# A change to a kernel

A Trainium2 kernel in Tile for eight cores. Each change is traced through the code before it is run; then its result is given, and at the end why.

## The inputs

From the reference program:

~~~python
D_MODEL = 1024
BATCH = 1
SEQ = 1024
DEPTH = 2
GRID_W = 64
CTX_LEN = 256
HEAD_DIM = 64
N_HEADS_TOTAL = D_MODEL // HEAD_DIM
A_HEADS = N_HEADS_TOTAL // 2
A_KV_HEADS = A_HEADS // 4
A_REP = A_HEADS // A_KV_HEADS
B_HEADS = N_HEADS_TOTAL // 4
C_HEADS = N_HEADS_TOTAL // 4
DIFF_DIM = HEAD_DIM // 2
WIN_H_MAX = 8
WIN_W = 16
Q_BLOCK = 128
FFN_DIM = ((8 * D_MODEL // 3 + 127) // 128) * 128
ROPE_THETA = 10000.0
EPS = 1e-6
IN_SIZES = (A_HEADS * HEAD_DIM, A_KV_HEADS * HEAD_DIM, A_KV_HEADS * HEAD_DIM,
            B_HEADS * HEAD_DIM, B_HEADS * HEAD_DIM, B_HEADS * HEAD_DIM,
            C_HEADS * HEAD_DIM, C_HEADS * HEAD_DIM, C_HEADS * HEAD_DIM)
IN_COLS = A_HEADS * HEAD_DIM + 2 * A_KV_HEADS * HEAD_DIM + 3 * B_HEADS * HEAD_DIM + 3 * C_HEADS * HEAD_DIM
kernel_name = "hybrid_gqa_natten_diffattn_convffn_prefix"
_drawn_inputs = setup_float32
def setup_float32(seed: int = 0) -> dict:
    key = jax.random.key(0)
    ks = jax.random.split(key, 26)
    D = D_MODEL
    def nrm(k, shape, s):
        return jax.random.normal(k, shape, jnp.float32) * s
    return {
        "x": nrm(ks[0], (BATCH, SEQ, D), 1.0),
        "c": nrm(ks[1], (BATCH, D), 1.0),
        "ctx": nrm(ks[2], (BATCH, CTX_LEN, D), 1.0),
        "c_ctx": nrm(ks[3], (D,), 1.0),
        "w_ada": nrm(ks[4], (DEPTH, D, 6 * D), 0.5 * D ** -0.5),
        "b_ada": nrm(ks[5], (DEPTH, 6 * D), 0.01),
        "g_norm1": 1.0 + nrm(ks[6], (DEPTH, D), 0.01),
        "w_in": nrm(ks[7], (DEPTH, D, IN_COLS), D ** -0.5),
        "gq_a": 1.0 + nrm(ks[8], (DEPTH, HEAD_DIM), 0.01),
        "gk_a": 1.0 + nrm(ks[9], (DEPTH, HEAD_DIM), 0.01),
        "gq_b": 1.0 + nrm(ks[10], (DEPTH, HEAD_DIM), 0.01),
        "gk_b": 1.0 + nrm(ks[11], (DEPTH, HEAD_DIM), 0.01),
        "rpb_b": nrm(ks[12], (DEPTH, B_HEADS, 2 * WIN_H_MAX - 1, 2 * WIN_W - 1), 0.02),
        "gq_c": 1.0 + nrm(ks[13], (DEPTH, DIFF_DIM), 0.01),
        "gk_c": 1.0 + nrm(ks[14], (DEPTH, DIFF_DIM), 0.01),
        "lambda_q1": nrm(ks[15], (DEPTH, DIFF_DIM), 0.1),
        "lambda_k1": nrm(ks[16], (DEPTH, DIFF_DIM), 0.1),
        "lambda_q2": nrm(ks[17], (DEPTH, DIFF_DIM), 0.1),
        "lambda_k2": nrm(ks[18], (DEPTH, DIFF_DIM), 0.1),
        "g_subln": 1.0 + nrm(ks[19], (DEPTH, 2 * DIFF_DIM), 0.01),
        "w_out": nrm(ks[20], (DEPTH, D, D), D ** -0.5),
        "g_norm2": 1.0 + nrm(ks[21], (DEPTH, D), 0.01),
        "w_up": nrm(ks[22], (DEPTH, D, 2 * FFN_DIM), D ** -0.5),
        "conv_w": nrm(ks[23], (DEPTH, 3, 2 * FFN_DIM), 3 ** -0.5),
        "conv_b": nrm(ks[24], (DEPTH, 2 * FFN_DIM), 0.01),
        "w_down": nrm(ks[25], (DEPTH, FFN_DIM, D), FFN_DIM ** -0.5),
    }
def setup_float32(seed=0):
    import zlib
    import numpy as np
    out = dict(_drawn_inputs(seed))
    spreads = {}
    factors = {'b_ada': 3.761,
     'g_norm1': 8.0,
     'gq_a': 8.0,
     'gk_a': 8.0,
     'gq_b': 8.0,
     'gk_b': 8.0,
     'rpb_b': 30.382,
     'gq_c': 8.0,
     'gk_c': 8.0,
     'lambda_q1': 8.0,
     'lambda_k1': 8.0,
     'lambda_q2': 8.0,
     'lambda_k2': 8.0,
     'g_subln': 42.158,
     'g_norm2': 8.0,
     'conv_b': 8.0}
    for name, (base, spread) in spreads.items():
        noise = np.random.default_rng([zlib.crc32(name.encode()), seed]).standard_normal(out[name].shape)
        drawn = base * np.exp(spread * noise) if base else spread * noise
        out[name] = __import__('jax').numpy.asarray(drawn.astype(out[name].dtype))
    for name, factor in factors.items():
        out[name] = (out[name] * factor).astype(out[name].dtype)
    return out
def setup_inputs():
    return {k: jnp.asarray(v).astype(jnp.bfloat16) for k, v in setup_float32(0).items()}
~~~

## The kernel

This version passes the check below. Parts that the changes do not touch are left out, as marked.

~~~python
import math
import numpy as np
import concourse.bass as bass
from concourse import mybir
BF = mybir.dt.bfloat16
F16 = mybir.dt.float16
F32 = mybir.dt.float32
ACTF = mybir.ActivationFunctionType
ALU = mybir.AluOpType
AX = mybir.AxisListType
ET = mybir.EngineType
GRP = [list(range(8))]
ALL = ("core_a", "core_b", "hbm")
EPS = 1e-6
P = 128
NT = 160
# ... lines 17 to 43 left out
def _mask_table():
    m = np.full((8, 128, 640), -1e30, np.float32)
    for p in range(8):
        r0 = 2 * _win_start(p)
        for q in range(128):
            r, c = 2 * p + q // 64, q % 64
            rs = min(max(r - 4, 0), 8)
            cs = min(max(c - 8, 0), 48)
# ... lines 52 to 59 left out
def kernel(tc, ins, outs):
    nc = tc.nc
    V, S, G, T = nc.vector, nc.scalar, nc.gpsimd, nc.tensor
# ... lines 63 to 81 left out
    with ExitStack() as es:
        cp = es.enter_context(tc.sbuf_pool(name="cst", bufs=1))
        ar = es.enter_context(tc.sbuf_pool(name="ar", bufs=1))
        wk = es.enter_context(tc.sbuf_pool(name="wk", bufs=1))
        pp = es.enter_context(tc.psum_pool(name="ps", bufs=1))
        dr = es.enter_context(tc.tile_pool(name="dr", bufs=1, space=bass.MemoryType.DRAM))
# ... lines 88 to 91 left out
        def aft(a, b):
            tc.add_manual_dep(a.ins, b.ins.name, mybir.DependencyInfo(mybir.DependencyClass.Sync, mybir.DependencyReason.DATA), reason="load order")
        def mm(out, lhsT, rhs, start=True, stop=True):
            return T.matmul(out, lhsT=lhsT, rhs=rhs, start=start, stop=stop)
        def order(a, b):
            tc.add_manual_dep(a.ins, b.ins.name, mybir.DependencyInfo(mybir.DependencyClass.NoSync, mybir.DependencyReason.DATA), reason="table order")
        LNEXP = "natural_log_exp_and_others"
        last_exp = [None]
        epst = cp.tile([P, 1], F32, name="epst")
        V.memset(epst[:], EPS)
        rowA = cp.tile([28, 128], BF, name="rowA")
        rowB = cp.tile([44, 128], BF, name="rowB")
        cbft = cp.tile([P, 384], BF, name="cbft")
        c16t = cp.tile([P, 1280], F16, name="c16t")
        nc.sync.dma_start(out=rowA[0:8], in_=ins["c"][0, :].rearrange("(k f) -> k f", f=128))
# ... lines 107 to 115 stand in the diff
        cin = ar.tile([32, 1024], BF, name="cin", offset=67584)
        nc.sync.dma_start(out=cin[:], in_=ins["ctx"][0])
        nc.scalar.dma_start(out=c16t[:], in_=d_c16[:, :])
        tload = S.preload_act_table_set(LNEXP)
        for nm, r, n in (("g_norm1", 0, 16), ("g_norm2", 16, 16)):
            nc.gpsimd.dma_start(out=rowB[r:r + n], in_=ins[nm][:, :].rearrange("l (k f) -> (l k) f", f=128))
        GR = {}
        r = 32
        for nm, d in (("gq_a", 64), ("gk_a", 64), ("gq_b", 64), ("gk_b", 64), ("gq_c", 32), ("gk_c", 32)):
            GR[nm] = r
            n = 128 // d
            nc.gpsimd.dma_start(out=rowB[r:r + 2].rearrange("p (j d) -> p j d", d=d), in_=ins[nm][:, :].unsqueeze(1).to_broadcast([2, n, d]))
            r += 2
        WIN = {"ckv": (1792, 512, 0), "akv": (512, 256, 8192), "cq": (1536, 256, 12288), "bkv": (1024, 512, 16384),
               "qa": (0, 512, 24576), "bq": (768, 256, 32768)}
        def load_win(l, w, names, after=None):
            for nm in names:
                c0, n, off = WIN[nm]
                w[nm] = ar.tile([P, 8, n], BF, name="win_%s%d" % (nm, l), offset=off)
                d = nc.sync.dma_start(out=w[nm][:], in_=ins["w_in"][l, :, c0:c0 + n].rearrange("(k p) n -> p k n", p=P))
                if after is not None:
                    aft(d, after)
        win = {}
        pid = nc.sync.partition_id()
        rope = cp.tile([P, 4, NT], F32, name="rope")
        nc.sync.dma_start(out=rope[:], in_=d_rope[bass.ds(pid, 1)].rearrange("o p a t -> (o p) a t"))
        ident16 = c16t[:, 0:128]
        b64, b32 = c16t[:, 128:256], c16t[:, 256:384]
        identb, onesb, flipb = cbft[:, 0:128], cbft[:, 128:256], cbft[:, 256:384]
        def sel(i, b):
            o = 384 + i * 224 + b * 32
            return c16t[:, o:o + 96]
        ones32 = cp.tile([P, 128], F32, name="ones32")
        G.memset(ones32[:], 1.0)
        mp64 = [cp.tile([P, 4, 65], F16, name="mp64_%d" % i) for i in range(2)]
        mp96 = [cp.tile([P, 4, 97], F16, name="mp96_%d" % i) for i in range(2)]
        mpx64 = cp.tile([P, 3, 65], F16, name="mpx64")
# ... lines 153 to 171 stand in the diff
        T.transpose(tp[:, 0:28], rowA[:], identb[0:28, 0:28])
        V.tensor_copy(vecA[:], tp[:, 0:28])
        xT = cp.tile([P, 8, NT], F32, name="xT")
        for hf in range(2):
            tp = pp.tile([P, 4, 256], BF, name="tpx", tag="t", bufs=6)
            for k in range(4):
                kk = hf * 4 + k
                T.transpose(tp[:, k, 0:128], xin[:, kk * 128:(kk + 1) * 128], identb)
                T.transpose(tp[:, k, 128:160], cin[:, kk * 128:(kk + 1) * 128], identb[0:32, 0:32])
            S.copy(xT[:, hf * 4:hf * 4 + 4, :], tp[:, :, 0:160])
        sc0 = cp.tile([P, 16], F32, name="sc0")
        se = cp.tile([P, 16], F32, name="se")
        S.activation(se[:], vecA[:, 0:16], ACTF.Exp, scale=-1.0)
# ... lines 185 to 191 left out
        mods = []
        def modulation(l):
            ps = pt("psm")
            for j in range(6):
                for k in range(8):
                    mm(ps[:, j * 4:j * 4 + 4], wada[l][:, k, j * 128:(j + 1) * 128], mv[:, k, :], k == 0, k == 7)
            pm = cp.tile([P, 6, 2], F32, name="pm%d" % l)
            psv = ps[:, 0:24].rearrange("p (j s) -> p j s", s=4)
            pa = cp.tile([P, 6, 2], F32, name="pa%d" % l)
            V.tensor_tensor(pa[:], psv[:, :, 0:2], vecA[:, 16 + 6 * l:22 + 6 * l].unsqueeze(2).to_broadcast([P, 6, 2]), ALU.add)
            V.tensor_tensor(pm[:], psv[:, :, 2:4], pa[:], ALU.add)
            return pm
        def mod_bcast(l, pm):
            mod = cp.tile([P, 8, 12], F32, name="mod%d" % l)
            with tc.collective(replica_groups=GRP, shared_outs=[mod[:]], sems=1) as cc:
                inc = cc.remote_dma_broadcast_einops(mod[:], pm[:].rearrange("p j s -> p (j s)"), remote_sem=cc.sems[0], repeat="R p f -> S p R f")
                cc.wait_inc(cc.sems[0], inc, acquire=[mod[:]])
                tr = cc.triggers[-1]
# ... lines 210 to 216 stand in the diff
        T.transpose(tp[:, 0:44], rowB[:], identb[0:44, 0:44])
        V.tensor_copy(vec[:], tp[:, 0:44])
        for j, (nm, sc) in enumerate((("gq_a", 0.125), ("gk_a", 1.0), ("gq_b", 0.125), ("gk_b", 1.0), ("gq_c", 32 ** -0.5), ("gk_c", 1.0))):
# ... lines 220 to 227 stand in the diff
        nc.gpsimd.dma_start(out=lrow[0:1, 256:384], in_=ins["g_subln"][:, :].rearrange("l d -> (l d)").unsqueeze(0))
        crow = [wk.tile([P, 128], BF, name="crow%d" % i, tag="crow%d" % i) for i in range(3)]
        cwf = ins["conv_w"][:, :, :].rearrange("l a (k f) -> (l a k) f", f=128)
        cbf_ = ins["conv_b"][:, :].rearrange("l (k f) -> (l k) f", f=128)
        nc.gpsimd.dma_start(out=crow[0][:], in_=cwf[0:128])
        nc.gpsimd.dma_start(out=crow[1][:], in_=cwf[128:256])
        nc.gpsimd.dma_start(out=crow[2][0:8], in_=cwf[256:264])
        nc.gpsimd.dma_start(out=crow[2][8:96], in_=cbf_)
        mask = cp.tile([P, 640], BF, name="mask")
        d = nc.sync.dma_start(out=mask[:], in_=d_mask[bass.ds(pid, 1)].rearrange("o p t -> (o p) t"))
        aft(d, tr0)
        id32 = cp.tile([P, 128], F32, name="id32")
        nc.gpsimd.dma_start(out=id32[:], in_=d_id32[:, :])
        R = dr.tile([4232], BF, name="R")
        zrow = cp.tile([1, 256], BF, name="zrow")
# ... lines 243 to 263 left out
        def late_setup():
# ... lines 265 to 287 left out
        def new_bias(l):
            biases.append(wk.tile([P, 4, 640], BF, name="bias%d" % l, tag="bias"))
        def build_bias(l, h):
# ... lines 291 to 298 left out
        rv = (0xFE40 >> (ppid * 2)) & 3
        MAN = {ET.PE, ET.Activation, ET.DVE, ET.Pool, ET.SP}
        class Norm:
# ... lines 302 to 312 left out
            def square(self, m0, n=1):
                S.activation(self.sq[:, m0:m0 + n, :self.W], xT[:, m0:m0 + n, :self.W], ACTF.Square)
            def summed(self, m):
                mm(self.ps[:, :self.W], onesb, self.sq[:, m, :self.W], m == 0, m == 7)
            def rstd(self):
                W = self.W
# ... lines 319 to 329 left out
            def apply(self, out, ox, oc, lo=None):
                W = self.W
                t = wk.tile([P, 8, NT], F32, name="tn", tag="tn")
# ... lines 333 to 364 left out
        for l in range(2):
            last = l == 1
            W = 128 if last else NT
            li = 0.8 - 0.6 * math.exp(-0.3 * l)
            lo = l == 0
            region = tc.manual_schedule(engines=MAN)
            region.__enter__()
            if nrm is None:
                nrm = Norm(0, 1, NT)
                for m in range(0, 8, 4):
                    nrm.square(m, 4)
                for m in range(8):
                    nrm.summed(m)
                nrm.rstd()
                nrm.scales()
# ... lines 380 to 398 stand in the diff
                    for part in range(2 if uselo else 1):
# ... lines 400 to 406 stand in the diff
                    S.activation(self.sq[:, 0:n, :Wn], self.pv[:, 0:n, :Wn], ACTF.Square, scale=1.0 / 16)
                def stat(self):
                    n, Wn = self.n, self.Wn
                    self.sv = pt("ss")[:, 0:480].rearrange("p (n t) -> p n t", t=NT)
                    mm(self.sv[:, 0:n, :Wn], self.blk, self.sq[:, 0:n, :Wn])
                    rs = self.rs = wk.tile([P, 3, NT], F32, name="rsh", tag="rsh", bufs=2)
                    S.activation(rs[:, 0:n, :Wn], self.sv[:, 0:n, :Wn], ACTF.Ln, bias=epst[:])
                    S.activation(rs[:, 0:n, :Wn], rs[:, 0:n, :Wn], ACTF.Exp, scale=-0.5)
                def rope(self, j0, n, g, which):
                    Wn = self.Wn
                    qn = wk.tile([P, 3, NT], F32, name="qn", tag="qn", bufs=2)
                    V.scalar_tensor_tensor(out=qn[:, 0:n, :Wn], in0=self.pv[:, j0:j0 + n, :Wn], scalar=g, in1=self.rs[:, j0:j0 + n, :Wn], op0=ALU.mult, op1=ALU.mult)
                    shf = wk.tile([P, 3, NT], F32, name="shf", tag="shf", bufs=2)
                    V.stream_shuffle(out=shf[:, 0:n, :Wn], in_=qn[:, 0:n, :Wn], mask=[i ^ 1 for i in range(32)])
                    t2 = wk.tile([P, 3, NT], F32, name="t2", tag="t2", bufs=2)
                    G.tensor_tensor(t2[:, 0:n, :Wn], shf[:, 0:n, :Wn], rope[:, which + 1, :Wn].unsqueeze(1).to_broadcast([P, n, Wn]), ALU.mult)
                    V.tensor_tensor(qn[:, 0:n, :Wn], qn[:, 0:n, :Wn], rope[:, which, :Wn].unsqueeze(1).to_broadcast([P, n, Wn]), ALU.mult)
                    return qn, t2
                def do_A(self, j0, n, g, dest, head0, between=None):
                    Wn = self.Wn
                    qn, t2 = self.rope(j0, n, g, 0)
                    if between is not None:
                        between()
                    for par in range(2):
                        sl = slice(64 * par, 64 * par + 64)
                        V.tensor_tensor(dest[0:64, head0 + par:head0 + 2 * n:2, :Wn], qn[sl, 0:n, :Wn], t2[sl, 0:n, :Wn], ALU.add)
                def do_B(self, j0, n, g, dest, head0):
                    Wn = self.Wn
                    for par in range(2):
                        sl = slice(64 * par, 64 * par + 64)
                        V.scalar_tensor_tensor(out=dest[0:64, head0 + par:head0 + 2 * n:2, :Wn], in0=self.pv[sl, j0:j0 + n, :Wn], scalar=g[sl], in1=self.rs[sl, j0:j0 + n, :Wn], op0=ALU.mult, op1=ALU.mult)
                def do_C1(self, g):
                    Wn = self.Wn
                    qn, t2 = self.rope(0, 2, g, 2)
                    V.tensor_tensor(qn[:, 0:2, :Wn], qn[:, 0:2, :Wn], t2[:, 0:2, :Wn], ALU.add)
                    hi = self.hi = wk.tile([P, 2, NT], F16, name="chi", tag="chi", bufs=2)
                    S.copy(hi[:, :, :Wn], qn[:, 0:2, :Wn])
                    lw = self.lw = wk.tile([P, 2, NT], F16, name="clo", tag="clo", bufs=2)
                    V.tensor_tensor(lw[:, :, :Wn], qn[:, 0:2, :Wn], hi[:, :, :Wn], ALU.subtract)
                def do_C2(self, dest, hb, lb):
                    Wn = self.Wn
                    for m0, n in ((0, 3), (3, 3), (6, 2)):
                        ps = pt("psc")
                        for m in range(m0, m0 + n):
                            c0 = (m - m0) * NT
                            mm(ps[0:96, c0:c0 + Wn], sel(m % 4, hb), self.hi[:, m // 4, :Wn], True, False)
                            mm(ps[0:96, c0:c0 + Wn], sel(m % 4, lb), self.lw[:, m // 4, :Wn], False, True)
                        src = ps[0:96, 0:480].rearrange("p (n t) -> p n t", t=NT)[:, 0:n, :Wn]
                        if m0 == 3:
                            V.tensor_copy(dest[0:96, m0:m0 + n, :Wn], src)
                        else:
                            S.copy(dest[0:96, m0:m0 + n, :Wn], src)
            def vproj(vt, a, b, np_, part):
                ps = pt("pv")
                if part == 0:
                    for (w, cs, c0, n) in ((win["akv"], 128, 0, 128), (win["bkv"], 256, 128, 256)):
                        for k in range(8):
                            mm(ps[0:np_, c0:c0 + n], h16[:, k, a:b], w[:, k, cs:cs + n], k == 0, k == 7)
                    S.copy(vt[0:np_, 0:6, 0:64], ps[0:np_, 0:384].rearrange("p (n d) -> p n d", d=64))
                else:
                    for k in range(8):
# ... lines 468 to 506 stand in the diff
            def load_wu(ci):
                t = ar.tile([P, 8, 512], BF, name="wu%d_%d" % (l, ci), offset=WUOFF[ci % 4])
# ... lines 509 to 529 stand in the diff
                src = ins["w_out"][l].rearrange("(a s h f) n -> s f a h n", a=2, s=2, h=4)[s]
# ... lines 531 to 538 stand in the diff
            O16 = wk.tile([P, 8 * NT], F16, name="O16", tag="sq8")[:, 0:1024].rearrange("p (k s d) -> p k s d", k=8, s=2)
            oc = wk.tile([P, 4, 64], F32, name="oc", tag="oc")
            xA = kABx[:].rearrange("p h r t -> p h (r t)")
            xC = kCx[:].rearrange("p h r t -> p h (r t)")
            def subln(ocv, dst):
                sq = wk.tile([P, 4, 64], F32, name="sqo", tag="sqo")
                n = ocv.shape[1]
                G.tensor_tensor(sq[:, 0:n], ocv, ocv, ALU.mult)
                rr = wk.tile([P, 4], F32, name="rr", tag="rr")
                V.tensor_reduce(out=rr[:, 0:n], in_=sq[:, 0:n], axis=AX.X, op=ALU.add)
                S.activation(rr[:, 0:n], rr[:, 0:n], ACTF.Ln, scale=1.0 / 64, bias=epst[:])
                S.activation(rr[:, 0:n], rr[:, 0:n], ACTF.Exp, scale=-0.5)
                G.tensor_tensor(sq[:, 0:n], ocv, rr[:, 0:n].unsqueeze(2).to_broadcast([P, n, 64]), ALU.mult)
                G.tensor_tensor(dst, sq[:, 0:n], gsubs[l][:].unsqueeze(1).to_broadcast([P, n, 64]), ALU.mult)
            class Quad:
# ... lines 554 to 559 stand in the diff
                    self.nkx = 5 if ty == "B" else 8
                    self.nk = self.nkx + 2
                    self.mp = (mp96 if ty == "C" else mp64)[idx % 2]
                    self.pts = {}
                    self.nM = 4
                def kidx(self, u):
                    return {"A": self.g, "B": 2 + u, "C": 4 * self.g + u}[self.ty]
                def kt_ap(self, u, kt):
# ... lines 568 to 577 stand in the diff
                        if self.ty == "B":
                            return vr[:, bass.ds(rv + kt, 1), blk * 66:blk * 66 + 65].rearrange("p o t -> p (o t)")
                        return vr[:, kt, blk * 66:blk * 66 + 65]
                    return vct[:, kt - self.nkx, blk * 66:blk * 66 + 65]
                def M(self, u):
                    D, ty, Kr = self.D, self.ty, self.Kr
# ... lines 584 to 610 stand in the diff
                        V.tensor_reduce(out=self.mp[:, :, D], in_=nm[:, :, 0:n], axis=AX.X, op=ALU.min)
                def Mfin(self):
                    D = self.D
                    mr = pt("mr")
                    for u in range(4):
                        mm(mr[0:D + 1, u * 128:(u + 1) * 128], self.mp[:, u, :], ident16)
                    S.copy(self.Q[D:D + 1, self.q0:self.q0 + 4, 0:128], mr[D:D + 1, :].rearrange("p (u t) -> p u t", u=4))
                def E(self, kt):
# ... lines 619 to 629 stand in the diff
                    S.activation(pe[:], st[:], ACTF.Exp)
                    self.pts[kt] = pe
                def PV(self, kt):
                    if kt == 0:
                        self.o = po("o")
                    for u in range(4):
                        mm(self.o[:, u * 66:u * 66 + 65], self.pts[kt][:, u * 128:(u + 1) * 128], self.v_ap(u, kt), kt == 0 and u == 0, kt == self.nk - 1 and u == 3)
                def N(self):
                    ty, g = self.ty, self.g
                    ov = self.o[:, 0:264].rearrange("p (u d) -> p u d", d=66)
                    rc = wk.tile([P, 4], F32, name="rc", tag="rc", bufs=2)
                    V.reciprocal(rc[:], ov[:, :, 64])
                    if ty != "C":
                        dst = O16[:, 0:4, g, :] if ty == "A" else O16[:, 4:8, 0, :]
# ... lines 644 to 651 left out
            class CtxQuad:
                def __init__(self):
# ... lines 654 to 657 left out
                    self.O16c = wk.tile([P, 4, 64], F16, name="O16c", tag="O16c")
# ... lines 659 to 679 left out
                def Mfin(self):
                    mr = pt("mrc")
                    for j in range(3):
                        mm(mr[0:65, j * 128:(j + 1) * 128], mpx64[:, j, :], ident16)
                    S.copy(QA[64:65, :, 128:160], mr[64:65, 0:256].rearrange("p (u t) -> p u t", t=32))
                    S.copy(QB[64:65, :, 128:160], mr[64:65, 256:384].rearrange("p (u t) -> p u t", t=32))
                    mr = pt("mrd")
                    for j in range(2):
                        mm(mr[0:97, j * 128:(j + 1) * 128], mpx96[:, j, :], ident16)
                    for j in range(2):
                        S.copy(QC[96:97, j:8:2, 128:160], mr[96:97, j * 128:(j + 1) * 128].rearrange("p (u t) -> p u t", t=32))
                def E(self, set_):
                    st = pt("stc")
# ... lines 693 to 707 stand in the diff
                        self.o = po("ocx")
                    o, pc = self.o, self.pc
                    for h in range(1 if set_ < 2 else 4):
                        for c in range(2):
                            if set_ < 2:
                                mm(o[:, set_ * 66:set_ * 66 + 65], pc[:, set_, c, :], vct[:, c, set_ * 66:set_ * 66 + 65], c == 0, c == 1)
                            else:
                                blk = (2 + h) if set_ == 2 else (6 + h)
                                mm(o[32 * h:32 * h + 32, set_ * 66:set_ * 66 + 65], pc[:, set_, c, 32 * h:32 * h + 32], vct[:, c, blk * 66:blk * 66 + 65], c == 0, c == 1)
                def N(self):
                    ov = self.o[:, 0:330].rearrange("p (u d) -> p u d", d=66)
                    rc = wk.tile([P, 5], F32, name="rcx", tag="rcx")
                    V.reciprocal(rc[:], ov[:, :, 64])
                    V.tensor_scalar(rc[:, 4:5], rc[:, 4:5], lams[l][:], None, op0=ALU.mult)
                    V.tensor_tensor(self.O16c[:, 0:3, :], ov[:, 0:3, 0:64], rc[:, 0:3].unsqueeze(2).to_broadcast([P, 3, 64]), ALU.mult)
                    ot = wk.tile([P, 4, 64], F32, name="otc", tag="ot", bufs=2)
                    V.tensor_tensor(ot[:, 0:2], ov[:, 3:5, 0:64], rc[:, 3:5].unsqueeze(2).to_broadcast([P, 2, 64]), ALU.mult)
                    occ = wk.tile([P, 1, 64], F32, name="occ", tag="occ")
                    G.tensor_tensor(occ[:], ot[:, 0:1], ot[:, 1:2], ALU.subtract)
                    subln(occ[:], self.O16c[:, 3:4, :])
            OT = wk.tile([P, 8, NT], F16, name="OT", tag="hlo")
            def out_half(hf):
                tp = pp.tile([P, 4, 128], F16, name="tpo", tag="t", bufs=6)
                for k in range(4):
                    T.transpose(tp[:, k, :], O16[:, 4 * hf + k].rearrange("p s d -> p (s d)"), ident16)
                (S.copy if hf else V.tensor_copy)(OT[:, 4 * hf:4 * hf + 4, 0:128], tp[:])
            def out_ctx(O16c):
                tp = pp.tile([P, 2, 128], F16, name="tpoc", tag="t", bufs=6)
# ... lines 736 to 764 stand in the diff
            for qi, q in enumerate(quads):
                for u in range(q.nM):
                    at(start - 13 + 2 * u, q.M, u)
                at(start - 3, q.Mfin)
                for kt in range(q.nk):
                    at(start + kt, q.E, kt)
                    at(start + kt + LAG, q.PV, kt)
# ... lines 772 to 783 stand in the diff
                d = nc.sync.dma_start(out=wd[:, k0:k0 + n, :], in_=ins["w_down"][l, k0 * 128:(k0 + n) * 128, :].rearrange("(k p) n -> p k n", p=P))
            load_wd(0, 7)
            W2 = 130 if last else 164
            mod = mods[l]
            def resid(ps, m, chunk, cx):
                V.scalar_tensor_tensor(out=xT[:, m, 0:128], in0=ps[:, 0:128], scalar=mod[:, 8 * chunk + m, 0:1], in1=xT[:, m, 0:128], op0=ALU.mult, op1=ALU.add)
                if not last:
                    V.scalar_tensor_tensor(out=xT[:, m, 128:160], in0=ps[:, cx:cx + 32], scalar=mod[:, 8 * chunk + m, 1:2], in1=xT[:, m, 128:160], op0=ALU.mult, op1=ALU.add)
            big = [pt("pwo") for _ in range(4)]
            psm = [big[m // 2][:, (m % 2) * 160:(m % 2) * 160 + 160] for m in range(8)]
            for m in range(8):
                for k in range(4):
                    mm(psm[m][:, :W], wo[:, k, m * 128:(m + 1) * 128], OT[:, k, :W], k == 0 and m % 2 == 0, False)
            out_half(1)
            nrm = Norm(l, 2, W)
# ... lines 799 to 816 left out
            cc = hcol[1]
            inc = cc.remote_dma_broadcast_einops(halv, hm[:].rearrange("p k c -> p (k c)"), remote_sem=cc.sems[0], repeat="R p f -> S p R f")
            cc.wait_inc(cc.sems[0], inc, acquire=[halv])
# ... lines 820 to 838 left out
            if not last:
                win = {}
            for ci in range(11):
# ... lines 842 to 860 left out
                if last and ci in (1, 2, 3, 4):
                    hf = ci % 2
# ... lines 863 to 903 left out
            else:
                every = [ar.tile([P, 8, 256], BF, name="every%d" % c, offset=8192 + 4096 * c) for c in range(4)]
                with tc.collective(replica_groups=GRP, shared_outs=[e[:] for e in every], sems=4) as cc:
                    for c in range(4):
                        cs = slice(c * 256, c * 256 + 256)
# ... lines 909 to 915 left out
                        inc = cc.remote_dma_broadcast_einops(every[c][:], om[:], remote_sem=cc.sems[c], repeat="R p f -> S p R f")
                        cc.wait_inc(cc.sems[c], inc, acquire=[every[c][:]])
# ... lines 918 to 923 left out
~~~

## The check

Each version is built for the chip and then run in the instruction-level simulator with its race detector on. The run must end, and the outputs must be finite and agree with the reference within bounds. A version can fail by a data race, a semaphore race, a deadlock, NaN or inf, wrong values, a read of memory that it has not written, or a refusal by the build. The simulator fills memory that was never written with NaN and refuses most reads of bytes that still belong to an earlier tile. Tile gives a tile its slot at its first write; tiles of one tag take their slots in the order in which the code first writes them, while other ready work may be reordered; a deadlock over slots is found when the kernel is built.

## Change 1, to the kernel above

~~~diff
--- before.py
+++ after.py
@@ -107,9 +107,7 @@
         nc.scalar.dma_start(out=rowA[8:16], in_=ins["c_ctx"][:].rearrange("(k f) -> k f", f=128))
         nc.scalar.dma_start(out=rowA[16:28], in_=ins["b_ada"][:, :].rearrange("l (k f) -> (l k) f", f=128))
         nc.scalar.dma_start(out=cbft[:], in_=d_cbf[:, :])
-        wada = []
-        for l in range(2):
-            wada.append(ar.tile([P, 8, 768], BF, name="wada%d" % l, offset=40960 + 12288 * l))
+        wada = [ar.tile([P, 8, 768], BF, name="wada0", offset=40960)]
         nc.sync.dma_start(out=wada[0][:], in_=ins["w_ada"][0].rearrange("(k p) n -> p k n", p=P))
         xin = ar.tile([P, 1024], BF, name="xin", offset=65536)
         nc.sync.dma_start(out=xin[:], in_=ins["x"][0])
@@ -153,19 +151,20 @@
         mpx96 = cp.tile([P, 2, 97], F16, name="mpx96")
         for t in mp64 + mp96 + [mpx64, mpx96]:
             G.memset(t[:], 0.0)
-        kABm = cp.tile([65, 6, NT], F16, name="kABm")
-        G.memset(kABm[64:65], 1.0)
-        kCm = cp.tile([97, 8, NT], F16, name="kCm")
-        G.memset(kCm[96:97], 1.0)
+        kABm = cp.tile([64, 6, NT], F16, name="kABm")
+        kCm = cp.tile([96, 8, NT], F16, name="kCm")
         vm = cp.tile([P, 10, 66], F16, name="vm")
         G.memset(vm[:], 1.0)
         vcm = cp.tile([32, 10, 66], F16, name="vcm")
         G.memset(vcm[:], 1.0)
         hal = cp.tile([P, 10, 8, 4], F16, name="hal")
         G.memset(hal[:], 0.0)
-        QA = cp.tile([65, 8, NT], F16, name="QA")
-        QB = cp.tile([65, 4, NT], F16, name="QB")
-        QC = cp.tile([97, 8, NT], F16, name="QC")
+        QA = cp.tile([P, 8, NT], F16, name="QA")
+        QB = cp.tile([P, 4, NT], F16, name="QB")
+        QC = cp.tile([P, 8, NT], F16, name="QC")
+        V.memset(QA[64:128], 0.0)
+        V.memset(QB[64:128], 0.0)
+        V.memset(QC[96:128], 0.0)
         vecA = cp.tile([P, 28], F32, name="vecA")
         vec = cp.tile([P, 44], F32, name="vec")
         tp = pp.tile([P, 1024], BF, name="tpv", tag="t", bufs=6)
@@ -210,7 +209,7 @@
             mods.append(mod[:].rearrange("p r (j s) -> p (r j) s", s=2))
             return tr
         tr0 = mod_bcast(0, modulation(0))
-        load_win(0, win, ("ckv", "akv", "bkv", "cq", "qa", "bq"), tr0)
+        load_win(0, win, ("akv", "bkv", "ckv", "qa", "bq", "cq"), tr0)
         gq = {}
         gsc = cp.tile([P, 12], F32, name="gsc")
         tp = pp.tile([P, 1024], BF, name="tpw", tag="t", bufs=6)
@@ -220,8 +219,6 @@
             V.tensor_scalar(gsc[:, 2 * j:2 * j + 2], vec[:, GR[nm]:GR[nm] + 2], sc, None, op0=ALU.mult)
             for l in range(2):
                 gq[nm, l] = gsc[:, 2 * j + l:2 * j + l + 1]
-        d = nc.sync.dma_start(out=wada[1][:], in_=ins["w_ada"][1].rearrange("(k p) n -> p k n", p=P))
-        aft(d, tr0)
         lrow = cp.tile([1, 384], BF, name="lrow")
         for j, nm in enumerate(("lambda_q1", "lambda_k1", "lambda_q2", "lambda_k2")):
             nc.gpsimd.dma_start(out=lrow[0:1, 0:256].rearrange("o (l j d) -> o l j d", l=2, d=32)[:, :, j, :], in_=ins[nm][:, :].unsqueeze(0))
@@ -380,19 +377,21 @@
             h16 = wk.tile([P, 8, 164], F16, name="h16", tag="h16")[:, :, 0:NT]
             hlo = wk.tile([P, 8, NT], F16, name="hlo", tag="hlo") if lo else None
             nrm.apply(h16, 0, 128, hlo)
-            kABr = ar.tile([65, 8, 6, NT], F16, name="kABr%d" % l, offset=40960)
-            kCr = ar.tile([97, 8, 8, NT], F16, name="kCr%d" % l, offset=56320)
+            kABr = ar.tile([P, 8, 6, NT], F16, name="kABr%d" % l, offset=40960)
+            kCr = ar.tile([P, 8, 8, NT], F16, name="kCr%d" % l, offset=56320)
             vr = ar.tile([P, 8, 660], F16, name="vr%d" % l, offset=76800)
             vct = ar.tile([P, 2, 660], F16, name="vct%d" % l, offset=87360)
             vcr = ar.tile([32, 8, 660], F16, name="vcr%d" % l, offset=90016)
-            kABx = ar.tile([65, 6, 8, 32], F16, name="kABx%d" % l, offset=97792)
-            kCx = ar.tile([97, 8, 8, 32], F16, name="kCx%d" % l, offset=100864)
-            kABf = kABr[:].rearrange("p r h t -> p r (h t)")
-            kCf = kCr[:].rearrange("p r h t -> p r (h t)")
+            kABx = ar.tile([P, 6, 8, 32], F16, name="kABx%d" % l, offset=100608)
+            kCx = wk.tile([P, 8, 8, 32], F16, name="kCx%d" % l, tag="tn")
+            V.memset(kABr[64:128], 1.0)
+            kABf = kABr[0:64].rearrange("p r h t -> p r (h t)")
+            kCf = kCr[0:96].rearrange("p r h t -> p r (h t)")
             class Heads:
                 def __init__(self, n, Wn, blk):
                     self.n, self.Wn, self.blk = n, Wn, blk
                     self.pst = pt("hd")
+                    self.first = True
                     self.pv = self.pst[:, 0:480].rearrange("p (n t) -> p n t", t=NT)
                 def proj(self, tiles, uselo=False):
                     Wn = self.Wn
@@ -400,7 +399,8 @@
                         hx = (h16, hlo)[part]
                         for j, (w, cs) in tiles:
                             for k in range(8):
-                                mm(self.pv[:, j, :Wn], w[:, k, cs:cs + 128], hx[:, k, :Wn], j == 0 and k == 0 and part == 0, j == self.n - 1 and k == 7 and part == uselo)
+                                mm(self.pv[:, j, :Wn], w[:, k, cs:cs + 128], hx[:, k, :Wn], self.first, j == self.n - 1 and k == 7 and part == uselo)
+                                self.first = False
                 def square(self):
                     n, Wn = self.n, self.Wn
                     self.sq = wk.tile([P, 3, NT], F16, name="sqh", tag="sqh", bufs=2)
@@ -468,39 +468,31 @@
                         mm(ps[0:np_, 0:256], h16[:, k, a:b], win["ckv"][:, k, 256:512], k == 0, k == 7)
                     S.copy(vt[0:np_, 6:10, 0:64], ps[0:np_, 0:256].rearrange("p (n d) -> p n d", d=64))
             wi = win
-            kc = Heads(2, NT, b32)
-            kc.proj(((0, (wi["ckv"], 0)), (1, (wi["ckv"], 128))), lo)
-            kc.square()
+            gath = tc.collective(replica_groups=GRP, shared_outs=[kABf, kCf, vr[:], vcr[:]], sems=4)
+            gc = gath.__enter__()
+            gw, gtr = [], []
+            def send(o, m):
+                i = len(gw)
+                gw.append((i, gc.remote_dma_broadcast_einops(o, m, remote_sem=gc.sems[i], repeat="R p f -> S p R f"), o))
+                gtr.append(gc.triggers[-1])
             ka = Heads(3, NT, b64)
-            ka.proj(((0, (wi["akv"], 0)),))
-            kc.stat()
-            ka.proj(((1, (wi["bkv"], 0)), (2, (wi["bkv"], 128))))
+            ka.proj(((0, (wi["akv"], 0)), (1, (wi["bkv"], 0)), (2, (wi["bkv"], 128))))
             ka.square()
-            kc.do_C1(gq["gk_c", l])
             vproj(vm, 0, 128, P, 0)
             ka.stat()
             vproj(vm, 0, 128, P, 1)
             ka.do_A(0, 1, gq["gk_a", l], kABm, 0, lambda: ka.do_B(1, 2, gq["gk_b", l], kABm, 2))
-            kc.do_C2(kCm, 3, 4)
+            send(kABf, kABm[:].rearrange("p h t -> p (h t)"))
+            send(vr[:], vm[:].rearrange("p n d -> p (n d)"))
+            V.memset(kCr[96:128], 1.0)
+            kc = Heads(2, NT, b32)
+            kc.proj(((0, (wi["ckv"], 0)), (1, (wi["ckv"], 128))), lo)
+            kc.square()
             vproj(vcm, 128, 160, 32, 0)
-            if l == 0:
-                pm1 = modulation(1)
+            kc.stat()
             vproj(vcm, 128, 160, 32, 1)
-            outs_ = [kABf, kCf, vr[:], vcr[:]]
-            if l == 0:
-                mod1 = cp.tile([P, 8, 12], F32, name="mod1")
-                outs_.append(mod1[:])
-            with tc.collective(replica_groups=GRP, shared_outs=outs_, sems=5) as cc:
-                sends = [(kCf, kCm[:].rearrange("p h t -> p (h t)")), (vr[:], vm[:].rearrange("p n d -> p (n d)")),
-                         (kABf, kABm[:].rearrange("p h t -> p (h t)")), (vcr[:], vcm[:].rearrange("p n d -> p (n d)"))]
-                if l == 0:
-                    sends.append((mod1[:], pm1[:].rearrange("p j s -> p (j s)")))
-                incs = [cc.remote_dma_broadcast_einops(o, m, remote_sem=cc.sems[i], repeat="R p f -> S p R f") for i, (o, m) in enumerate(sends)]
-                for i, (o, m) in enumerate(sends):
-                    cc.wait_inc(cc.sems[i], incs[i], acquire=[o])
-                trig = cc.triggers[3]
-            if l == 0:
-                mods.append(mod1[:].rearrange("p r (j s) -> p (r j) s", s=2))
+            send(vcr[:], vcm[:].rearrange("p n d -> p (n d)"))
+            kc.do_C1(gq["gk_c", l])
             wo = ar.tile([P, 8, 1024], BF, name="wo%d" % l, offset=0)
             wus = {}
             WUOFF = [16384, 24576, 32768, 93184]
@@ -509,21 +501,23 @@
                 for u in range(2):
                     nc.sync.dma_start(out=t[:, :, u * 256:(u + 1) * 256], in_=ins["w_up"][l, :, u * 2816 + ci * 256:u * 2816 + ci * 256 + 256].rearrange("(k p) n -> p k n", p=P))
                 wus[ci] = t
+            q0 = Heads(3, W, b64)
+            q0.proj(((0, (wi["qa"], 0)), (1, (wi["qa"], 128)), (2, (wi["qa"], 256))))
+            q0.square()
+            kc.do_C2(kCm, 3, 4)
+            send(kCf, kCm[:].rearrange("p h t -> p (h t)"))
+            for i, inc, o in gw:
+                gc.wait_inc(gc.sems[i], inc, acquire=[o])
+            gath.__exit__(None, None, None)
+            trig = gtr[-1]
+            q1 = Heads(3, W, b64)
+            q1.proj(((0, (wi["qa"], 384)), (1, (wi["bq"], 0))))
+            q0.stat()
+            q1.proj(((2, (wi["bq"], 128)),))
+            q1.square()
+            q0.do_A(0, 3, gq["gq_a", l], QA, 0)
+            q1.stat()
             qc = Heads(2, W, b32)
-            qc.proj(((0, (wi["cq"], 0)), (1, (wi["cq"], 128))), lo)
-            qc.square()
-            q0 = Heads(3, W, b64)
-            q0.proj(((0, (wi["qa"], 0)),))
-            qc.stat()
-            q0.proj(((1, (wi["qa"], 128)), (2, (wi["qa"], 256))))
-            q0.square()
-            qc.do_C1(gq["gq_c", l])
-            q1 = Heads(3, W, b64)
-            q1.proj(((0, (wi["qa"], 384)),))
-            q0.stat()
-            qc.do_C2(QC, 2, 0)
-            q1.proj(((1, (wi["bq"], 0)), (2, (wi["bq"], 128))))
-            q1.square()
             for q4 in range(4):
                 nc.sync.dma_start(out=vct[32 * q4:32 * q4 + 32], in_=vcr[:, q4:8:4, :])
             for s in range(2):
@@ -531,8 +525,13 @@
                 for a in (0, 1):
                     d = nc.sync.dma_start(out=wo[64 * s:64 * s + 64, 4 * a:4 * a + 4, :], in_=src[:, a])
                     aft(d, trig)
-            for ci in range(3):
-                load_wu(ci)
+            load_wu(0)
+            if l == 0:
+                wada.append(ar.tile([P, 8, 768], BF, name="wada1", offset=28672))
+                nc.sync.dma_start(out=wada[1][:], in_=ins["w_ada"][1].rearrange("(k p) n -> p k n", p=P))
+            else:
+                load_wu(1)
+                load_wu(2)
             halv = hal[:, 1:9].rearrange("p r k c -> p r (k c)")
             new_bias(l)
             bias = biases[l]
@@ -554,6 +553,7 @@
                 def __init__(self, ty, g, idx):
                     self.ty, self.g = ty, g
                     self.D = 96 if ty == "C" else 64
+                    self.R = P
                     self.Kr = kCr if ty == "C" else kABr
                     self.Kx = xC if ty == "C" else xA
                     self.Q, self.q0 = {"A": (QA, 4 * g), "B": (QB, 0), "C": (QC, 4 * g)}[ty]
@@ -568,10 +568,10 @@
                     D = self.D
                     if kt < self.nkx:
                         if self.ty == "B":
-                            return self.Kr[0:65, bass.ds(rv + kt, 1), 2 + u, 0:128].rearrange("p o t -> p (o t)")
-                        return self.Kr[0:D + 1, kt, self.kidx(u), 0:128]
+                            return self.Kr[:, bass.ds(rv + kt, 1), 2 + u, 0:128].rearrange("p o t -> p (o t)")
+                        return self.Kr[:, kt, self.kidx(u), 0:128]
                     c = kt - self.nkx
-                    return self.Kx[0:D + 1, self.kidx(u), c * 128:(c + 1) * 128]
+                    return self.Kx[:, self.kidx(u), c * 128:(c + 1) * 128]
                 def v_ap(self, u, kt):
                     blk = {"A": self.g, "B": 2 + u, "C": 6 + 2 * self.g + u // 2}[self.ty]
                     if kt < self.nkx:
@@ -584,27 +584,27 @@
                     if u == 0:
                         self.nm = wk.tile([P, 4, 3], F32, name="nm", tag="nm", bufs=3)
                     nm = self.nm
-                    qx = self.Q[0:D, self.q0 + u, 0:128]
+                    qx = self.Q[:, self.q0 + u, 0:128]
                     if ty == "B":
                         sx = pt("sx")
                         mm(sx[:], identb, bias[:, u, 0:512], True, False)
-                        mm(sx[:], qx, Kr[0:64, bass.ds(rv, 4), 2 + u, 0:128], False, True)
+                        mm(sx[:], qx, Kr[:, bass.ds(rv, 4), 2 + u, 0:128], False, True)
                         V.tensor_reduce(out=nm[:, u, 0:1], in_=sx[:], axis=AX.X, op=ALU.max, negate=True)
                         sx = pt("sx")
                         mm(sx[:, 0:128], identb, bias[:, u, 512:640], True, False)
-                        mm(sx[:, 0:128], qx, Kr[0:64, bass.ds(rv + 4, 1), 2 + u, 0:128], False, True)
-                        mm(sx[:, 128:384], qx, xA[0:64, 2 + u, :])
+                        mm(sx[:, 0:128], qx, Kr[:, bass.ds(rv + 4, 1), 2 + u, 0:128], False, True)
+                        mm(sx[:, 128:384], qx, xA[:, 2 + u, :])
                         V.tensor_reduce(out=nm[:, u, 1:2], in_=sx[:, 0:384], axis=AX.X, op=ALU.max, negate=True)
                     else:
                         ki = self.kidx(u)
                         for hf in range(2):
                             sx = pt("sx")
-                            mm(sx[:], qx, Kr[0:D, 4 * hf:4 * hf + 4, ki, 0:128])
+                            mm(sx[:], qx, Kr[:, 4 * hf:4 * hf + 4, ki, 0:128])
                             V.tensor_reduce(out=nm[:, u, hf:hf + 1], in_=sx[:], axis=AX.X, op=ALU.max, negate=True)
                         if u % 2 == 1:
                             sc_ = pt("sc")
                             for v in (u - 1, u):
-                                mm(sc_[:, (v % 2) * 256:(v % 2) * 256 + 256], self.Q[0:D, self.q0 + v, 0:128], self.Kx[0:D, self.kidx(v), :])
+                                mm(sc_[:, (v % 2) * 256:(v % 2) * 256 + 256], self.Q[:, self.q0 + v, 0:128], self.Kx[:, self.kidx(v), :])
                             V.tensor_reduce(out=nm[:, u - 1:u + 1, 2], in_=sc_[:].rearrange("p (a b) -> p a b", a=2), axis=AX.X, op=ALU.max, negate=True)
                     if u == 3:
                         n = 2 if ty == "B" else 3
@@ -619,11 +619,11 @@
                     D, Q, q0, ty = self.D, self.Q, self.q0, self.ty
                     st = pt("st")
                     if ty == "A":
-                        mm(st[:], self.kt_ap(0, kt), Q[0:65, q0:q0 + 4, 0:128])
+                        mm(st[:], self.kt_ap(0, kt), Q[:, q0:q0 + 4, 0:128])
                     else:
                         for u in range(4):
                             w = ty == "B" and kt < self.nkx
-                            mm(st[:, u * 128:(u + 1) * 128], self.kt_ap(u, kt), Q[0:D + 1, q0 + u, 0:128], True, not w)
+                            mm(st[:, u * 128:(u + 1) * 128], self.kt_ap(u, kt), Q[:, q0 + u, 0:128], True, not w)
                             if w:
                                 mm(st[:, u * 128:(u + 1) * 128], bias[:, u, kt * 128:(kt + 1) * 128], identb, False, True)
                     pe = wk.tile([P, 512], F16, name="pe", tag="pe", bufs=12)
@@ -693,15 +693,15 @@
                     for c in range(2):
                         rk = slice(128 * c, 128 * c + 128)
                         if set_ < 2:
-                            mm(st[:, c * 128:(c + 1) * 128], xA[0:65, set_, rk], QA[0:65, 4 * set_:4 * set_ + 4, 128:160])
+                            mm(st[:, c * 128:(c + 1) * 128], xA[:, set_, rk], QA[:, 4 * set_:4 * set_ + 4, 128:160])
                         else:
                             for h in range(4):
                                 o_ = st[:, c * 128 + 32 * h:c * 128 + 32 * h + 32]
                                 if set_ == 2:
-                                    mm(o_, xA[0:65, 2 + h, rk], QB[0:65, h, 128:160])
+                                    mm(o_, xA[:, 2 + h, rk], QB[:, h, 128:160])
                                 else:
                                     m = 2 * h + set_ - 3
-                                    mm(o_, xC[0:97, m, rk], QC[0:97, m, 128:160])
+                                    mm(o_, xC[:, m, rk], QC[:, m, 128:160])
                     S.activation(self.pc[:, set_].rearrange("p c t -> p (c t)"), st[:, 0:256], ACTF.Exp)
                 def PV(self, set_):
                     if set_ == 0:
@@ -736,29 +736,48 @@
                 for a in range(2):
                     T.transpose(tp[:, a, :], O16c[:, 2 * a:2 * a + 2].rearrange("p s d -> p (s d)"), ident16)
                 S.copy(OT[:, :, 128:160], tp[:].rearrange("p a (h t) -> p (a h) t", t=32))
-            quads = [Quad("C", 0, 0), Quad("C", 1, 1), Quad("A", 0, 0)]
+            quads = [Quad("A", 0, 0), Quad("A", 1, 1), Quad("B", 0, 0), Quad("C", 0, 0)]
             if not last:
                 cq_ = CtxQuad()
                 quads.append(cq_)
-            quads += [Quad("A", 1, 1), Quad("B", 0, 0)]
+            quads.append(Quad("C", 1, 1))
             events = {}
             def at(pos, f, *a):
                 events.setdefault(pos, []).append((f, a))
             def x_copy(d, s_):
                 G.tensor_copy(d[:].rearrange("p h r t -> p r h t"), s_[:, :, :, 128:160])
-            at(-14, x_copy, kCx, kCr)
-            at(-4, q0.do_A, 0, 3, gq["gq_a", l], QA, 0)
-            at(-2, x_copy, kABx, kABr)
-            at(-3, q1.stat)
-            at(1, q1.do_A, 0, 1, gq["gq_a", l], QA, 6, lambda: q1.do_B(1, 2, gq["gq_b", l], QB, 0))
-            if l == 0:
-                at(8, late_setup)
-            for h in range(4):
-                at(10 + 2 * h, build_bias, l, h)
             hcol = [None]
             def halo_entry():
-                hcol[0] = tc.collective(replica_groups=GRP, shared_outs=[halv], sems=1)
+                o = [halv]
+                if l == 0:
+                    o.append(mod1[:])
+                hcol[0] = tc.collective(replica_groups=GRP, shared_outs=o, sems=2)
                 hcol.append(hcol[0].__enter__())
+            if l == 0:
+                mod1 = cp.tile([P, 8, 12], F32, name="mod1")
+                pm1 = []
+                mods.append(mod1[:].rearrange("p r (j s) -> p (r j) s", s=2))
+            def mod1_send():
+                cc = hcol[1]
+                inc = cc.remote_dma_broadcast_einops(mod1[:], pm1[0][:].rearrange("p j s -> p (j s)"), remote_sem=cc.sems[1], repeat="R p f -> S p R f")
+                cc.wait_inc(cc.sems[1], inc, acquire=[mod1[:]])
+                load_wu(1)
+                load_wu(2)
+            at(-14, x_copy, kABx, kABr)
+            at(-12, qc.proj, ((0, (wi["cq"], 0)),), lo)
+            at(-10, qc.proj, ((1, (wi["cq"], 128)),), lo)
+            at(-10, qc.square)
+            at(-8, q1.do_A, 0, 1, gq["gq_a", l], QA, 6, lambda: q1.do_B(1, 2, gq["gq_b", l], QB, 0))
+            at(-6, qc.stat)
+            for h in range(4):
+                at(-5 + 2 * h, build_bias, l, h)
+            at(2, qc.do_C1, gq["gq_c", l])
+            at(4, x_copy, kCx, kCr)
+            at(7, qc.do_C2, QC, 2, 0)
+            if l == 0:
+                at(12, late_setup)
+                at(14, lambda: pm1.append(modulation(1)))
+                at(18, mod1_send)
             at(12, halo_entry)
             start = 0
             LAG = 3
@@ -772,12 +791,16 @@
                 at(start + q.nk - 1 + LAG, q.N)
                 if q is quads[-1]:
                     at(start + 5, out_half, 0)
-                if not last and q is quads[-2]:
-                    at(start + 6, out_ctx, cq_.O16c)
+                if not last and q is quads[-1]:
+                    at(start + 9, out_ctx, cq_.O16c)
                 start += q.nk
             for pos in sorted(events):
                 for f, a in events[pos]:
                     f(*a)
+            if not last:
+                G.memset(QA[64:65], 0.0)
+                G.memset(QB[64:65], 0.0)
+                G.memset(QC[96:97], 0.0)
             load_wu(3)
             wd = ar.tile([P, FFT, 1024], BF, name="wd%d" % l, offset=40960)
             def load_wd(k0, n, after=None):
~~~

### Trace

1. Inventory, in diff order.
- `wada` keeps only layer 0. `wada1` moves to offset 28672, loaded inside layer 0.
- `kABm`/`kCm` lose the row of ones. `QA`/`QB`/`QC` grow to 128 rows, and the tail rows are zeroed.
- The first weight load order changes, and the early `wada[1]` DMA goes.
- `kABr`/`kCr` grow to 128 rows. `kABx` moves to 100608, `kCx` moves to wk tag `tn`, and the tails are set to 1.0. `Heads` gains `first`.
- One gather collective is held open with four sends. `qc` work moves into the event list.
- `wu1`/`wu2` load late in layer 0. Quad M and E operands take all 128 rows.
- Quad order becomes A, A, B, C, ctx, C. `mod1` travels in the halo collective. Row 64/96 of Q is re-zeroed after layer 0.

2. Are all 128 contraction rows defined? `V.memset(QA[64:128], 0.0)` covers 64..127, and `dest[0:64, ...]` writes 0..63. QA heads: `q0.do_A` gives 0..5, `q1.do_A` gives 6 and 7. QB gets 0..3 from `do_B`. QC rows 0..95 come from `do_C2` in groups 0-2, 3-5 and 6-7, rows 96..127 from the memset. On the key side the gather fills `kABr[0:64]` and `V.memset(kABr[64:128], 1.0)` the rest; `kCr` is 0:96 plus 96:128. `x_copy` copies all partitions, so `kABx` and `kCx` are full. No row is left as NaN.

3. Is the product right? In E, A/B: row 64 is (-max)·1 and rows 65..127 are 0·1. C: row 96 likewise, rows 97..127 zero. In M, row D must be 0, since `qx` now includes it. Layer 0: the memset gives 0, and each quad's `Mfin` writes only its own `q0:q0+4`, after its four M calls. A0 M stands at -13..-7 with Mfin at -3; A1 reads heads 4..7 at -3..3, which A0's Mfin leaves alone. Layer 1 would start with the old maxima, but `G.memset(QA[64:65], 0.0)`, with `QB` and `QC[96:97]`, stands after all events of layer 0. Starts 64 and 96 and F16 SBUF are legal for Pool. `CtxQuad.M` is left out and unchanged by the diff.

4. Offsets in bytes. `kABr` is 8·6·160·2 = 15360: 40960..56320. `kCr` is 20480: to 76800. `vr` is 10560: to 87360. `vct` ends at 90000. `vcr` is 90016..100576. `kABx` is 3072: 100608..103680, which clears `vcr` and stays below the former top of 104960. Fewer rows in a tile never saved bytes on the others, so the wider tiles cost no space.

5. `kCx` under tag `tn`: 4096 bytes in a slot of 5120. `tn` order is apply's `t`, then `kCx` (position 4), then norm 2's `t`. The last reads of `kCx` are in the C1 quad, before `Norm(l, 2, W)` is emitted. No cycle shows.

6. `wo` at 0..16384 covers `ckv`, `akv` and `cq` (12288..16384), and its DMA is now written before `qc.proj` at -12 and -10. Could it overwrite `cq`, or deadlock? Its slot comes at the first write and needs the release of `cq`, which depends on all accessors, so SP waits for those matmuls. Does PE need SP to get there? Before -10, PE runs q0/q1 work and A0's M(0) and M(1), which read QA, `kABr` and `kABx`. The first is local, the second comes from the gather sent earlier, and the third is copied by Pool. None comes from `vct`, `wo` or `wu0`. The DMA is only delayed. `aft(d, trig)` names the kCf trigger, emitted earlier.

7. `wada1` is 28672..40960, over qa (to 32768) and bq (to 36864); both are last read by `q1.proj`, already emitted. `modulation(1)` at 14 reads `wada[1]`. `load_wu(1)` at 24576 and `load_wu(2)` at 32768 follow at 18 and wait for it. In layer 1 all three load at once over dead tiles.

8. `Heads.first`: the qc matmul with `first_mm` is j=0, k=0, part=0 at -12. The j=1 columns at -10 have no start flag; the PSUM page says the first clears the bits of the whole bank, so they overwrite on part 0, k=0 and add afterwards. Other groups use other tiles, hence other banks. The bank is held from -12 to `do_C1` at 2, one of six `t` slots, leaving five for sx, sc, st, mr and stat.

9. wk rings of two. `rsh`: q0.rs is read by `q0.do_A`, q1.rs by -8, and qc.rs is written at -6. `sqh`: q1.sq is read by `q1.stat` before qc.sq at -10. `chi`/`clo`: kc's are read by `kc.do_C2` first. `hlo` is last read at -10, while `OT` in that tag is first written at 47. `h16` is rewritten only by norm 2.

10. Event times. Starts: A0 0, A1 10, B 20, C0 27, ctx 37. B's M begins at 7; bias heads are built at -5, -3, -1 and 1. C0's M begins at 14, after `do_C2` at 7 and `kCx` at 4. A1's M at -3 follows `q1.do_A` at -8. `late_setup` at 12 precedes C0's N at 39. With five ctx sets, C1 starts at 42, ctx N falls at 44 and `out_ctx` at 51; `out_half(0)` at 47 needs the A quads, done by 22. `mp64[0]` serves A0 until -3 and B from 13. The inner lines of C's N and of `build_bias` are left out.

11. Collectives. Gather: send i uses sems[i] for 0..3, each waited once with its own `inc`, then exit. `V.memset(kCr[96:128], 1.0)` inside the scope touches rows outside `kCf = kCr[0:96]`, so no remote write meets it. Source and destination partition counts agree (64, 128, 32, 96). Halo: `sems=2`, mod1 on sems[1], halo on sems[0]. Entry at 12 precedes the send at 18, and `pm1` is filled at 14. `mods[1]` is appended before layer 1 needs it. In layer 1 `o` has only `halv`.

12. Weighing. No certain fault was found. The riskiest new access is `qc.proj` reading `cq` after the `wo` DMA is written. It is closed by the release that waits for all accessors, and by PE needing nothing from SP before position -10. Next is M reading row 64 in layer 1, closed by `G.memset(QA[64:65], 0.0)`. What remains is how the builder handles local writes in an open collective and the unseen lines. The forecast is a pass.

Verdict before the run: it passes the check (chance of passing: 77 in 100).

### Result

The version passed the check.

## Why change 1 passed

A near version produced NaN or inf:

~~~text
concourse.bass_interp.WorkerFailure: Worker process crashed during simulation: 1 (exit code 1), 2 (exit code 1), 3 (exit code 1), 4 (exit code 1), 5 (exit code 1), 8 (exit code 1)
Worker 1 raised bass_rust.NonfiniteError: tpoc_1552 has 32768 nan elements, 100%
(The other workers' errors are in this exception's `raised`, and on stderr.)
~~~

From that version to this one:

~~~diff
--- before.py
+++ after.py
@@ -792,6 +792,6 @@
                 if q is quads[-1]:
                     at(start + 5, out_half, 0)
-                if not last and q is quads[-2]:
-                    at(start + 6, out_ctx, cq_.O16c)
+                if not last and q is quads[-1]:
+                    at(start + 9, out_ctx, cq_.O16c)
                 start += q.nk
             for pos in sorted(events):
~~~

The near version broke at the context output. The new list in layer 0 is A, A, B, C, context, C, so `quads[-2]` in layer 0 has become `cq_` itself. With `nk` of 10, 10, 7 and 10, the context quad starts at 37. The line that sets its `nk` is left out, but the printed `N` reads `self.o[:, 0:330]`, which is five blocks of 66 columns, and `PV` writes one block per set. With five sets, `N` stands at 37 + 5 - 1 + 3 = 44.

The near version kept `quads[-2]` and `start + 6`. That put `out_ctx` at 43, one position before the `N` that fills `self.O16c`. Events are emitted by `for pos in sorted(events)`, so the transposes stood ahead of the writes and read unwritten bytes. The message fits: `tpoc_1552 has 32768 nan elements, 100%`, and `[P, 2, 128]` is 32768 elements.

In this version `quads[-1]` starts at 42, and `start + 9` puts `out_ctx` at 51, after 44. In the kernel before the change `quads[-2]` was the A quad after the context quad: `out_ctx` at 41, `N` at 37.

The rule comes from the code and the check: emission order decides which write a read depends on, and memory never written is NaN. The waits that Tile adds cannot repair a reader placed before its writer.

On a chip. No chip run of this version is shown, and a pass in the simulator leaves that open.

The trace in hindsight. Step 10 decided it: "ctx N falls at 44 and `out_ctx` at 51" is the order the near version lacked. It rests on "five ctx sets", a count whose own line is left out but which the five blocks read by the printed `N` support.

Step 8 is false in "leaving five": `q1.pst` is also read until `q1.do_A` at -8, so if `pt` draws on tag `t`, four remain from -12 to -8 and five after. The definition of `pt` is left out.

Step 12 names `qc.proj` on `cq` as the riskiest access; the near run shows the placing of `out_ctx` to be a real one, and the trace closed it without ranking it. The pass settles, for the simulator, the doubts about local memsets in the open collective and about the left-out lines.

To carry over. When a list of work items is reordered, recompute every event placed through an index such as `quads[-2]`, and check that each reader's event is emitted after the event that writes its buffer.
